# A change to a kernel

A Trainium2 kernel in Tile. Each change is traced through the code before it is run; then its result is given, and at the end why.

## The inputs

From the reference program:

~~~python
D_MODEL = 1024
BATCH = 1
SEQ = 256
DEPTH = 2
D_MIX = D_MODEL
HEAD_DIM = 64
RET_HEADS = 4
RET_WIDTH = RET_HEADS * HEAD_DIM
RET_CHUNK = 128
ROPE_BASE = 10000.0
NSA_HEADS = 8
NSA_KV_HEADS = 2
NSA_GROUP = NSA_HEADS // NSA_KV_HEADS
NSA_WIDTH = NSA_HEADS * HEAD_DIM
NSA_KV_WIDTH = NSA_KV_HEADS * HEAD_DIM
CMP_LEN = 32
CMP_STRIDE = 16
SEL_LEN = 64
N_SELECT = 16
WINDOW = 512
NSA_QBLOCK = 64
N_BRANCH = 3
FORCE_SCORE = 1.0e4
LRU_WIDTH = D_MIX - RET_WIDTH - NSA_WIDTH
LRU_BLOCKS = 4
LRU_BLOCK_DIM = LRU_WIDTH // LRU_BLOCKS
CONV_WIDTH = 4
LRU_C = 8.0
DEEPNORM_ALPHA = (2.0 * DEPTH) ** 0.25
DEEPNORM_BETA = (8.0 * DEPTH) ** -0.25
LN_EPS = 1e-5
IN_SIZES = (RET_WIDTH,) * 4 + (NSA_WIDTH,) + (NSA_KV_WIDTH,) * 6 + (NSA_WIDTH, NSA_HEADS * N_BRANCH, LRU_WIDTH, LRU_WIDTH)
D_IN = sum(IN_SIZES)
IN_SPLIT_POINTS = tuple(int(v) for v in np.cumsum(IN_SIZES)[:-1])
N_MIXERS = 2
DSW_GROUPS = ((128, 1), (512, 4), (2048, 16))
DSW_N_GROUPS = len(DSW_GROUPS)
def setup_inputs(seed=0):
    out = dict(first_inputs(seed))
    for name, value in second_inputs(seed + 1).items():
        if name != "x":
            out[name + "_2"] = value
    return out
def setup_inputs(seed=0):
    import zlib
    import numpy as np
    out = dict(_drawn_inputs(seed))
    spreads = {}
    factors = {'nsa_cmp_pos': 4.6,
     'lru_conv_b': 4.727,
     'lru_b_a': 8.0,
     'lru_b_x': 8.0,
     'norm_mix_2': 6.167,
     'norm_ffn_2': 3.516,
     'a_q_gain_2': 8.0,
     'a_k_gain_2': 8.0,
     'b_q_gain_2': 8.0,
     'b_k_gain_2': 8.0}
    for name, (base, spread) in spreads.items():
        noise = np.random.default_rng([zlib.crc32(name.encode()), seed]).standard_normal(out[name].shape)
        drawn = base * np.exp(spread * noise) if base else spread * noise
        out[name] = __import__('jax').numpy.asarray(drawn.astype(out[name].dtype))
    for name, factor in factors.items():
        out[name] = (out[name] * factor).astype(out[name].dtype)
    return out
~~~

## The kernel

This version passes the check below. Parts that the changes do not touch are left out, as marked.

~~~python
import math
from contextlib import ExitStack
import numpy as np
import concourse.bass as bass
import concourse.tile as tile
from concourse import mybir
F32 = mybir.dt.float32
F32R = mybir.dt.float32r
AF = mybir.ActivationFunctionType
OP = mybir.AluOpType
AX = mybir.AxisListType
S, D, DEPTH, DFF = 256, 1024, 2, 4096
ALPHA = (2.0 * DEPTH) ** 0.25
LN_EPS, RMS_EPS = 1e-5, 1e-6
NEG = -1e30
BIG = 3.0e38
NSA_C0 = 1024
REL_BUCKETS, REL_MAX = 32, 2048
def _pair(c0):
    return np.concatenate([np.r_[c0 + 64 * r:c0 + 64 * r + 64, c0 + 64 * (4 + r):c0 + 64 * (4 + r) + 64]
                           for r in range(4)])
def _chunks():
    r8 = list(range(8))
    halves = (r8[:4], r8[4:])
    ng, nq = _pair(2304), _pair(1024)
    out = {}
    for l in range(DEPTH):
# ... lines 28 to 40 left out
        out["B", l, "ng1"] = ("w_in", l, r8, ng[256:])
        for i, rows in enumerate(((0, 1), (6, 7), (2, 3), (4, 5))):
            out["O", l, i] = ("w_out", l, list(rows), np.r_[0:1024])
    for i in range(DEPTH):
        if i == 0:
            for s in range(4):
                for b, n in enumerate("qkv"):
                    cols = np.concatenate([b * 1536 + g * 512 + s * 128 + np.arange(128) for g in range(3)])
                    for j in (0, 1):
                        out["d" + n, s, j] = ("a_w_qkv_2", 0, halves[j], cols)
            for j in range(2):
                out["do", j] = ("a_w_o_2", 0, [2 * j, 2 * j + 1], np.r_[0:1024])
        else:
            for s in range(4):
                cols = np.r_[256 * s:256 * s + 256]
                for j in (0, 1):
                    out["mqk", s, j] = ("b_w_qkv_2", 0, halves[j], np.r_[cols, 1024 + cols])
                out["mv", s] = ("b_w_qkv_2", 0, r8, 2048 + cols)
            for j in range(4):
                out["mo", j] = ("b_w_o_2", 0, [2 * j, 2 * j + 1], np.r_[0:1024])
        for c in range(16):
            out["f1", i, c] = ("ffn_w1_2", i, r8, np.r_[256 * c:256 * c + 256])
            out["f2", i, c] = ("ffn_w2_2", i, [2 * c, 2 * c + 1], np.r_[0:1024])
    return out
CHUNKS = _chunks()
OFFS, _o = {}, 0
for _k, (_a, _l, _r, _c) in CHUNKS.items():
    OFFS[_k] = (_o, len(_r), len(_c))
    _o += 128 * len(_r) * len(_c)
W_TOTAL = _o
T_COS, T_SIN, T_NSIN = 0, 64, 128
T_DEC, T_MASK, T_CM, T_VT, T_BD = 192, 1216, 1472, 1504, 1552
T_N = 2064
P_POS, P_CW, P_CB, P_BA, P_BX, P_LAM, P_GAIN, P_G = 0, 128, 144, 148, 152, 156, 160, 164
P_N = 196
def _wrow(name, l, r):
    if name == "w_out" and 2 <= r < 6:
        return _pair(256)[(r - 2) * 128:(r - 1) * 128]
    return np.arange(r * 128, r * 128 + 128)
def _pack_weights(inp):
    w = np.empty(W_TOTAL, np.float32)
    for k, (a, l, rows, cols) in CHUNKS.items():
        off, nk, n = OFFS[k]
        m = 64 * nk * n
        for i in range(2):
            r = np.stack([_wrow(a, l, x) for x in rows[i * nk // 2:(i + 1) * nk // 2]], axis=1)
            w[off + i * m:off + i * m + m] = np.asarray(inp[a])[l][r.reshape(-1)][:, cols].reshape(-1)
    return w
def _table():
# ... lines 90 to 98 left out
    for h in range(4):
        g = math.log(1.0 - 2.0 ** (-5.0 - h))
        d = q[None] - p[:, None]
        t[:, T_DEC + 256 * h:T_DEC + 256 * h + 256] = np.where(d >= 0, np.exp(np.maximum(d, 0) * g), 0.0) * 0.125
    t[:, T_MASK:T_MASK + 256] = np.where(128 + p[:, None] >= q[None], 0.0, NEG)
    for i in range(2):
        n = np.arange(16)
        ok = (16 * n[None] + 31 <= (p + 128 * i)[:, None]) & (n[None] < 15)
        t[:, T_CM + 16 * i:T_CM + 16 * i + 16] = np.where(ok, 0.0, NEG)
        v = np.full((128, 8, 3), 0.5, np.float32)
        v[:, :, 0] = np.where(p + 128 * i >= 31, 0.5, 0.0)[:, None]
        t[:, T_VT + 24 * i:T_VT + 24 * i + 24] = v.reshape(128, 24)
    bd = np.zeros((2, 4, 16, 4, 2, 64), np.float32)
    for g in range(2):
        for r in range(4):
            bd[g, r, :, r, g] = 1.0
    t[:, T_BD:T_BD + 512] = bd.reshape(128, 512)
    return np.concatenate([np.eye(128, dtype=np.float32), t], axis=1)
def _bucket(dist):
    n = np.maximum(dist, 0)
    nf = np.maximum(n, 1).astype(np.float32)
    half = REL_BUCKETS // 2
    large = half + (np.log(nf / np.float32(half)) / np.float32(math.log(REL_MAX / half))
                    * np.float32(REL_BUCKETS - half)).astype(np.int32)
    return np.where(n < half, n, np.minimum(large, REL_BUCKETS - 1))
def _onehot():
    o = np.zeros((33, 4, 384), np.float32)
    for m in range(384):
        d = 255 - m
        for g in range(4):
            ok = d >= 0 and (d <= 128 if g == 0 else d % (1, 4, 16, 1)[g] == 0)
            o[int(_bucket(np.array(d))) if ok else 32, g, m] = 1.0
    return o.reshape(33, 4 * 384)
def _pack_params(inp):
    f = {k: np.asarray(v) for k, v in inp.items()}
    p = np.empty((128, P_N), np.float32)
    for l in range(DEPTH):
        for kv in range(2):
            a = f["nsa_cmp_pos"][l, kv].reshape(16, 2, 64).transpose(2, 1, 0).reshape(64, 32)
            c = P_POS + 64 * l + 32 * kv
            p[:64, c:c + 32] = a
            p[64:, c:c + 32] = a
        p[:, P_CW + 8 * l:P_CW + 8 * l + 8] = f["lru_conv_w"][l].reshape(4, 2, 128).transpose(2, 1, 0).reshape(128, 8)
        for c, n in ((P_CB, "lru_conv_b"), (P_BA, "lru_b_a"), (P_BX, "lru_b_x"), (P_LAM, "lru_lambda")):
            p[:, c + 2 * l:c + 2 * l + 2] = f[n][l].reshape(2, 128).T
    for i, n in enumerate(("a_q_gain_2", "a_k_gain_2", "b_q_gain_2", "b_k_gain_2")):
        p[:64, P_GAIN + i] = f[n][0]
        p[64:, P_GAIN + i] = f[n][0]
    for i, (n, l) in enumerate((("norm_mix_2", 0), ("norm_ffn_2", 0), ("norm_mix_2", 1), ("norm_ffn_2", 1))):
        p[:, P_G + 8 * i:P_G + 8 * i + 8] = f[n][l].reshape(8, 128).T
    return p
def _pack(inp):
    f = {k: np.asarray(v) for k, v in inp.items()}
    x = f["x"].reshape(S, D)
    bd = np.zeros((128, DEPTH, 2, 2, 128), np.float32)
    for l in range(DEPTH):
        for i, n in enumerate(("lru_w_a", "lru_w_x")):
            for b in range(4):
                o = 64 * (b % 2)
                bd[o:o + 64, l, i, b // 2, o:o + 64] = f[n][l, b]
    rel = np.full((33, 24), NEG, np.float32)
    rel[:32] = f["rel_bias_2"]
    cw = f["nsa_cmp_w"].reshape(DEPTH, 2, 16, 128, 64).transpose(0, 3, 1, 2, 4).reshape(DEPTH, 128, 2048)
    return {
        "wts": _pack_weights(f),
        "xT": np.ascontiguousarray(x.reshape(S, 8, 128).transpose(2, 1, 0)).reshape(128, 8 * S),
        "xn": x.reshape(2, 128, D),
        "par": _pack_params(f),
        "tab": _table(),
        "onehot": _onehot(),
        "rel": rel,
        "bd": bd.reshape(128, DEPTH * 512),
        "cw": np.ascontiguousarray(cw),
        "lng": f["ln_g"],
# ... lines 173 to 175 left out
    def __init__(self, hs, ls, per, n):
        self.hs, self.ls, self.per, self.n = hs, ls, per, n
    def h(self, k):
        i, j = divmod(k, self.per)
        return self.hs[i][:, j * self.n:(j + 1) * self.n]
    def l(self, k):
        i, j = divmod(k, self.per)
        return self.ls[i][:, j * self.n:(j + 1) * self.n]
BANKS = {"acc": 2, "o": 1, "s": 3, "t": 2}
OUT_TAGS = ("acc", "acc", "o", "t")
EARLY = (0, 1)
TLSIM = True
R_BUFS = 4
W_BUFS = 7
E2_BUFS = 8
Y_BUFS = 4
PR_BUFS = 4
PT_BUFS = 4
LONG_BUFS = 6
def body(ctx, tc, a, out, stop=None):
    nc = tc.nc
    V, A, T, G = nc.vector, nc.scalar, nc.tensor, nc.gpsimd
    wts = a["wts"]
    cst = ctx.enter_context(tc.tile_pool(name="cst", bufs=1))
    wp = ctx.enter_context(tc.tile_pool(name="wp", bufs=3))
    ap_ = ctx.enter_context(tc.tile_pool(name="act", bufs=1))
    sp = ctx.enter_context(tc.tile_pool(name="small", bufs=3))
    ctx1 = ctx.enter_context(ExitStack())
    one = ctx1.enter_context(tc.tile_pool(name="block1", bufs=1))
    ps = ctx.enter_context(tc.tile_pool(name="ps", bufs=4, space=bass.MemoryType.PSUM))
    dr = ctx.enter_context(tc.tile_pool(name="dr", bufs=1, space=bass.MemoryType.DRAM))
    def e2(name="e2"):
        return ap_.tile([128, 512], F32, name=name, tag="e2", bufs=E2_BUFS)
    def bank(tag, name):
        return ps.tile([128, 512], F32, name=name, tag=tag, bufs=BANKS[tag])
    def small(n, name):
        return sp.tile([128, n], F32, name=name, tag=name)
    def load(key):
        off, nk, n = OFFS[key]
        per = nk // 2
        hs, ls = [], []
        for i in range(2):
            raw = wp.tile([128, 1024], F32, name="wr", tag="wr", bufs=R_BUFS)
            r = raw[:, :per * n]
            nc.sync.dma_start(r, bass.AP(tensor=wts.tensor, offset=wts.offset + off + i * 128 * per * n,
                                         ap=[[per * n, 128], [1, per * n]]))
            h = wp.tile([128, 1024], F32R, name="wh", tag="wh", bufs=W_BUFS)
            l = wp.tile([128, 1024], F32R, name="wl", tag="wl", bufs=W_BUFS)
            split(h[:, :per * n], l[:, :per * n], r)
            hs.append(h)
            ls.append(l)
        return Chunk(hs, ls, per, n)
    def mm3(o, sh, sl, mh, ml, start, stop):
        T.matmul(o, sh, mh, start=start, stop=False)
        T.matmul(o, sh, ml, start=False, stop=False)
        T.matmul(o, sl, mh, start=False, stop=stop)
    def new_xT():
        return (ap_.tile([128, 8, S], F32R, name="xh", tag="xh"), ap_.tile([128, 8, S], F32R, name="xl", tag="xl"))
    def split(h, l, src):
        A.activation(h, src, AF.Copy)
        V.tensor_tensor(l, src, h.bitcast(F32), op=OP.subtract)
    xh, xl = new_xT()
    first = []
    for i in range(4):
        x0 = e2("xT0")
        nc.sync.dma_start(x0, a["xT"][:, 512 * i:512 * i + 512])
        split(xh[:, 2 * i:2 * i + 2], xl[:, 2 * i:2 * i + 2], x0.rearrange("p (k s) -> p k s", k=2))
        if i % 2 == 0:
            first.append(load(("A1", 0, i // 2)))
    ident = cst.tile([128, 128], F32, name="ident")
    tab = one.tile([128, T_N], F32, name="tab")
    par = cst.tile([128, P_N], F32, name="par")
    nc.sync.dma_start(ident, a["tab"][:, :128])
    nc.sync.dma_start(tab[:, :T_DEC], a["tab"][:, 128:128 + T_DEC])
    xn = [cst.tile([128, D], F32, name=f"xn{t}") for t in range(2)]
    rel = cst.tile([33, 24], F32, name="rel")
    mask = tab[:, T_MASK:T_MASK + 256]
    nhalf = cst.tile([128, 16], F32, name="nhalf")
    G.memset(nhalf, -0.5)
    bias_d = dr.tile([40, 384], F32, name="bias_d")
    sp4 = cst.tile([128, 4], F32, name="sp4")
    nsp4 = cst.tile([128, 4], F32, name="nsp4")
    hb = cst.tile([128, 8], F32, name="hb")
    gains = cst.tile([128, 2], F32, name="gains")
    def setup():
        nc.sync.dma_start(par, a["par"])
        nc.sync.dma_start(tab[:, T_DEC:], a["tab"][:, 128 + T_DEC:])
        nc.sync.dma_start(rel, a["rel"])
        for t in range(2):
            nc.sync.dma_start(xn[t], a["xn"][t])
        lam = par[:, P_LAM:P_LAM + 4]
        V.tensor_scalar(hb, par[:, P_BA:P_BA + 8], 0.5, None, op0=OP.mult)
        nlam, e, z, z2, s_ = (small(4, n) for n in ("nlam", "lame", "lamz", "lamz2", "lams"))
        V.tensor_scalar(nlam, lam, -1.0, None, op0=OP.mult)
        V.tensor_tensor(e, lam, nlam, op=OP.min)
        A.activation(e, e, AF.Exp)
        V.tensor_scalar(z, e, 2.0, None, op0=OP.add)
        V.reciprocal(z, z)
        V.tensor_tensor(z, z, e, op=OP.mult)
        V.tensor_tensor(z2, z, z, op=OP.mult)
        V.memset(s_, 1.0 / 19)
        for j in range(8, -1, -1):
            V.tensor_tensor(s_, s_, z2, op=OP.mult)
            V.tensor_scalar(s_, s_, 1.0 / (2 * j + 1), None, op0=OP.add)
        V.tensor_tensor(s_, s_, z, op=OP.mult)
        V.tensor_scalar(nlam, nlam, 0.0, 4.0, op0=OP.max, op1=OP.mult)
        V.scalar_tensor_tensor(sp4, s_, 8.0, nlam, op0=OP.mult, op1=OP.add)
        V.tensor_scalar(nsp4, sp4, -1.0, None, op0=OP.mult)
        for i in range(2):
            c = P_GAIN + 2 * i
            V.scalar_tensor_tensor(gains[:, i:i + 1], par[:, c:c + 1], 0.125, par[:, c + 1:c + 2],
                                   op0=OP.mult, op1=OP.mult)
    def biases():
        for g in range(4):
            m = 8 if g < 3 else 16
            c0 = 8 * g if g < 3 else 0
            oh = e2("oh")
            nc.sync.dma_start(oh[:33, :384], a["onehot"][:, g * 384:(g + 1) * 384])
            b_ps = bank("t", "bps")
            T.matmul(b_ps[:m, :384], rel[:, c0:c0 + m], oh[:33, :384], start=True, stop=True)
            b_sb = e2("bsb")
            A.activation(b_sb[:m, :384], b_ps[:m, :384], AF.Copy)
            nc.sync.dma_start(bias_d[8 * g:8 * g + m, :], b_sb[:m, :384])
    def bias_rows(dst, rows):
        for k, (row, n) in enumerate(rows):
            src = bias_d[row:row + 1, :]
            for b in range(4):
                nc.sync.dma_start(dst[32 * b:32 * b + 32, k * n:k * n + n],
                                  bass.AP(tensor=src.tensor, offset=src.offset + 96 - 32 * b,
                                          ap=[[1, 32], [384, n], [1, 256]]))
        V.stream_shuffle(dst, dst, [31 - i for i in range(32)])
    def a_proj(chunks, out_, t):
        ks = [(c, k) for c in chunks for k in range(2 * c.per)]
        q = slice(t * 128, t * 128 + 128)
        for i, (c, k) in enumerate(ks):
            mm3(out_, xh[:, i, q], xl[:, i, q], c.h(k), c.l(k), i == 0, i == len(ks) - 1)
    def b_proj(c, j, o):
        for k in range(8):
            q = slice(j * 128, j * 128 + 128)
            T.matmul(o, c.h(k)[:, q], xh[:, k], start=k == 0, stop=False)
            T.matmul(o, c.h(k)[:, q], xl[:, k], start=False, stop=False)
            T.matmul(o, c.l(k)[:, q], xh[:, k], start=False, stop=k == 7)
    def b_pair(key, name):
        c = load(key)
        o = bank("acc", name)
        for j in range(2):
            b_proj(c, j, o[:, j * 256:(j + 1) * 256])
        return o
    def rpow(o, v, n):
        G.tensor_tensor(o, v, nhalf[:, :n], op=OP.pow)
    def new_y():
        return (ap_.tile([128, 2, S], F32R, name="yh", tag="yh", bufs=Y_BUFS),
                ap_.tile([128, 2, S], F32R, name="yl", tag="yl", bufs=Y_BUFS))
    def accumulators():
        x = [bank(t, "o") for t in OUT_TAGS]
        return [x[:2], x[2:]]
    def o_proj(keys, ys, last=2):
        os_ = accumulators()
        n = len(keys)
        cs = {}
        def part(i, t):
            c = cs[i]
            for k in range(2):
                q = slice(t * 128, t * 128 + 128)
                for hf in range(2):
                    w = slice(hf * 512, hf * 512 + 512)
                    yh, yl = ys[i]
                    mm3(os_[t][hf], yh[:, k, q], yl[:, k, q], c.h(k)[:, w], c.l(k)[:, w],
                        i == 0 and k == 0, i == n - 1 and k == 1)
# ... lines 345 to 354 left out
    def softmax_unit(segs, groups, gate=None):
# ... lines 356 to 358 left out
        pr = pool.tile([128, pcols], F32, name="pr", tag="pr", bufs=PR_BUFS)
        nm, dn = small(8, "anm"), small(4, "adn")
        for i, (q, k, n, m) in enumerate(segs):
            c0 = int(cols[i])
            if c0 % 512 == 0:
                s = bank("s", "as")
            T.matmul(s[:, c0 % 512:c0 % 512 + n], q, k, start=True, stop=True)
            V.tensor_tensor_reduce(pr[:, c0:c0 + n], s[:, c0 % 512:c0 % 512 + n], m, -1.0, BIG, OP.add, OP.min,
                                   nm[:, i:i + 1])
        for i, g in enumerate(groups):
            c = slice(int(cols[g[0]]), int(cols[g[-1] + 1]))
            mi = nm[:, g[0]:g[0] + 1]
            if len(g) > 1:
                mi = nm[:, ns:ns + 1]
                V.tensor_reduce(mi, nm[:, g[0]:g[-1] + 1], axis=AX.X, op=OP.min)
            A.activation(pr[:, c], pr[:, c], AF.Exp, scale=-1.0, bias=mi, accum_out=dn[:, i:i + 1])
        V.reciprocal(dn[:, :ng], dn[:, :ng])
        if gate is not None:
            V.tensor_tensor(dn[:, :ng], dn[:, :ng], gate, op=OP.mult)
        for i, g in enumerate(groups):
            c = slice(int(cols[g[0]]), int(cols[g[-1] + 1]))
            V.tensor_scalar(pr[:, c], pr[:, c], dn[:, i:i + 1], None, op0=OP.mult)
        pt = pool.tile([128, pcols], F32, name="pt", tag="pt", bufs=PT_BUFS)
        for c0 in range(0, w, 512):
            n = min(512, w - c0)
            tp = bank("t", "atp")
            for j in range(0, n, 128):
                T.transpose(tp[:, j:j + 128], pr[:, c0 + j:c0 + j + 128], ident)
            A.activation(pt[:, c0:c0 + n], tp[:, :n], AF.Copy)
        return pt
    pool, pcols = one, 512
    def hybrid(l, lnw, nxt):
        nonlocal xh, xl
        ys = [new_y() for _ in range(4)]
        qkT = ap_.tile([128, 4, S], F32, name="qkT", tag="qT", bufs=4)
        c1 = first if l == 0 else [load(("A1", l, i)) for i in (0, 1)]
        if l == 0:
            setup()
        c3 = [load(("A3", l, i)) for i in (0, 1)]
        o1, o3 = [None] * 2, [None] * 2
        v = ap_.tile([128, 2, 384], F32, name="nv", tag="v", bufs=2)
        gate = []
        for t in range(2):
            o1[t] = bank("acc", "A1o")
            a_proj(c1, o1[t], t)
            o3[t] = bank("acc", "A3o")
            a_proj(c3, o3[t][:, :280], t)
        for t in range(2):
            A.activation(v[:, t, :256], o3[t][:, :256], AF.Copy)
            g = small(24, "gate")
            A.activation(g, o3[t][:, 256:280], AF.Tanh, scale=0.5)
            V.scalar_tensor_tensor(g, g, 1.0, tab[:, T_VT + 24 * t:T_VT + 24 * t + 24], op0=OP.add, op1=OP.mult)
            gate.append(g)
            cos, sin, nsin = (tab[:, c + 32 * t:c + 32 * t + 32] for c in (T_COS, T_SIN, T_NSIN))
            t1, t2 = e2("rot1"), e2("rot2")
            src = o1[t].rearrange("p (h c d) -> p h c d", c=2, d=32)
            V.tensor_tensor(t1.rearrange("p (h d) -> p h d", d=32), o1[t].rearrange("p (h d) -> p h d", d=32),
                            cos[:, None, :].to_broadcast([128, 16, 32]), op=OP.mult)
            t2v = t2.rearrange("p (h c d) -> p h c d", c=2, d=32)
            V.tensor_tensor(t2v[:, :, 0], src[:, :, 1], nsin[:, None, :].to_broadcast([128, 8, 32]), op=OP.mult)
            V.tensor_tensor(t2v[:, :, 1], src[:, :, 0], sin[:, None, :].to_broadcast([128, 8, 32]), op=OP.mult)
            V.tensor_tensor(t1, t1, t2, op=OP.add)
            tp = bank("t", "rtp")
            for j in range(4):
                T.transpose(tp[:, j * 128:(j + 1) * 128], t1[:, j * 128:(j + 1) * 128], ident)
            A.activation(qkT[:, :, t * 128:t * 128 + 128], tp.rearrange("p (j s) -> p j s", j=4), AF.Copy)
        cw = []
        for kv in range(2):
            cw.append(wp.tile([128, 1024], F32, name="wr", tag="wr", bufs=R_BUFS))
            nc.sync.dma_start(cw[kv], a["cw"][l][:, kv * 1024:kv * 1024 + 1024])
        o = b_pair(("B", l, "kvc"), "kvc")
        t2s = []
        for j in range(2):
            t2 = e2("t2")
            pos = par[:, P_POS + 64 * l + 32 * j:P_POS + 64 * l + 32 * j + 32].rearrange("p (b c) -> p b c", b=2)
            for g in range(2):
                ks = o[g * 64:g * 64 + 64, j * 256:(j + 1) * 256]
                for b in range(2):
                    src = bass.AP(tensor=ks.tensor, offset=ks.offset + b, ap=[ks.ap[0], [2, 16], [16, 15]])
                    V.tensor_tensor(t2[b * 64:b * 64 + 64, :480].rearrange("p (c g n) -> p c g n", g=2, n=15)[:, :, g],
                                    src, pos[g * 64:g * 64 + 64, b, :, None].to_broadcast([64, 16, 15]), op=OP.add)
            t2s.append(t2)
        o = b_pair(("B", l, "ksw"), "ksw")
        kT = one.tile([128, 2, S], F32, name="kT", tag="long", bufs=LONG_BUFS)
        A.activation(kT.rearrange("p b s -> p (b s)"), o, AF.Copy)
        qT = ap_.tile([128, 4, S], F32, name="qT", tag="qT", bufs=4)
        for i in range(2):
            o = b_pair(("B", l, f"nq{i}"), "nq")
            A.activation(qT[:, 2 * i:2 * i + 2].rearrange("p j s -> p (j s)"), o, AF.Copy, scale=0.125)
        c2 = [load(("A2", l, i)) for i in (0, 1)]
        rv = ap_.tile([128, 2, 384], F32, name="rv", tag="v", bufs=2)
        rg = one.tile([128, 2, 256], F32, name="rg", tag="long", bufs=LONG_BUFS)
        for t in range(2):
            o = bank("acc", "A2o")
            a_proj(c2, o, t)
            A.activation(rv[:, t, :256], o[:, :256], AF.Copy)
            A.activation(rg[:, t], o[:, 256:], AF.Tanh, scale=0.5)
            V.scalar_tensor_tensor(rg[:, t], rg[:, t], 1.0, o[:, 256:], op0=OP.add, op1=OP.mult)
        yp = bank("o", "yp")
        for h in range(4):
            p, b = h // 2, slice(64 * (h % 2), 64 * (h % 2) + 64)
# ... lines 460 to 471 left out
        st, mv, rs4 = small(48, "rst"), small(16, "rmv"), small(8, "rrs")
# ... lines 473 to 493 left out
        kcb = one.tile([128, 32], F32, name="kcb", tag="kcb", bufs=1)
        vcT = one.tile([64, 128], F32, name="vcT", tag="vcT", bufs=1)
# ... lines 496 to 503 left out
        vcb = one.tile([128, 512], F32, name="vcb", tag="long", bufs=LONG_BUFS)
        V.tensor_tensor(vcb.rearrange("p (e d) -> p e d", d=64), vr[:, None, :64].to_broadcast([128, 8, 64]),
                        tab[:, T_BD:T_BD + 512].rearrange("p (e d) -> p e d", d=64), op=OP.mult)
        pcT = one.tile([128, S], F32, name="pcT", tag="pcT", bufs=1)
        for t in range(2):
# ... lines 509 to 512 left out
            pc = one.tile([128, 8, 16], F32, name="pc", tag="pc", bufs=2)
# ... lines 514 to 518 left out
            V.tensor_reduce(mx, pc, axis=AX.X, op=OP.max)
            V.tensor_tensor(pc, pc, mx[:, :, None].to_broadcast([128, 8, 16]), op=OP.subtract)
            A.activation(pc, pc, AF.Exp)
            V.tensor_reduce(rc, pc, axis=AX.X, op=OP.add)
            V.reciprocal(rc, rc)
            V.tensor_tensor(rc, rc, gate[t].rearrange("p (h b) -> p h b", b=3)[:, :, 0], op=OP.mult)
            V.tensor_tensor(pc, pc, rc[:, :, None].to_broadcast([128, 8, 16]), op=OP.mult)
            pcp = bank("t", "pcp")
            T.transpose(pcp[:, :128], pc.rearrange("p h n -> p (h n)"), ident)
            A.activation(pcT[:, q], pcp[:, :128], AF.Copy)
        att = [one.tile([128, 2, S], F32, name="att", tag="long", bufs=LONG_BUFS) for _ in range(2)]
        for r in range(4):
            for t in range(2):
                n = 128 * (t + 1)
                q = slice(t * 128, t * 128 + 128)
                hs = range(2)
                sg = [[(qT[64 * g:64 * g + 64, r, q], kT[64 * g:64 * g + 64, b, :n], n, mask[:, 256 - n:])
                       for b in range(2)] for g in hs]
                if t == 0:
                    gt = gate[0].rearrange("p (g r b) -> p g r b", g=2, r=4)[:, :, r, 1:]
                    pt = softmax_unit(sg[0] + sg[1], [[0], [1], [2], [3]], gt)
                    pts = [pt[:, :256], pt[:, 256:512]]
                else:
                    pts = [softmax_unit(sg[g], [[0], [1]], gate[1][:, 3 * (4 * g + r) + 1:3 * (4 * g + r) + 3])
                           for g in hs]
                op = bank("o", "nop")
                T.matmul(op[:, :128], vcb[:, r * 128:(r + 1) * 128], pcT[:, q], start=True, stop=False)
                for b in range(2):
                    for j in range(t + 1):
                        for g in hs:
                            c = b * n + j * 128
                            T.matmul(op[64 * g:64 * g + 64, :128], v[:, j, 128 * b + 64 * g:128 * b + 64 * g + 64],
                                     pts[g][:, c:c + 128], start=False, stop=b == 1 and j == t)
                A.activation(att[r // 2][:, r % 2, q], op[:, :128], AF.Copy, scale=0.5)
        bdw = one.tile([128, 512], F32, name="bdw", tag="long", bufs=LONG_BUFS)
        nc.sync.dma_start(bdw, a["bd"][:, l * 512:l * 512 + 512])
        o = b_pair(("B", l, "lx"), "lx")
        lxp = one.tile([128, 2, 260], F32, name="lxp", tag="lxp", bufs=1)
        G.memset(lxp[:, :, :4], 0.0)
        A.activation(lxp[:, :, 4:], o.rearrange("p (j s) -> p j s", j=2), AF.Copy)
        xc = e2("xc")
        la, lt, li = e2("la"), e2("lt"), e2("li")
        for j in range(2):
            q = slice(j * 256, j * 256 + 256)
            w = P_CW + 8 * l + 4 * j
            V.tensor_scalar(xc[:, q], lxp[:, j, 4:260], par[:, w + 3:w + 4], par[:, P_CB + 2 * l + j:P_CB + 2 * l + j + 1],
                            op0=OP.mult, op1=OP.add)
            for k in (2, 1, 0):
                V.scalar_tensor_tensor(xc[:, q], lxp[:, j, 1 + k:257 + k], par[:, w + k:w + k + 1], xc[:, q],
                                       op0=OP.mult, op1=OP.add)
            gp = bank("t", "lgp")
            for i in range(2):
                b0 = i * 256 + j * 128
                T.matmul(gp[:, i * 256:(i + 1) * 256], bdw[:, b0:b0 + 128], xc[:, q], start=True, stop=True)
            cj = 2 * l + j
            th = e2("lth")
            A.activation(th[:, :256], gp[:, :256], AF.Tanh, scale=0.5, bias=hb[:, cj:cj + 1])
            A.activation(li[:, q], gp[:, 256:], AF.Tanh, scale=0.5, bias=hb[:, 4 + cj:5 + cj])
            A.activation(la[:, q], th[:, :256], AF.Exp, scale=nsp4[:, cj:cj + 1], bias=nsp4[:, cj:cj + 1])
            A.activation(lt[:, q], th[:, :256], AF.Tanh, scale=sp4[:, cj:cj + 1], bias=sp4[:, cj:cj + 1])
        a2 = e2("a2")
        V.tensor_tensor(a2, la, la, op=OP.mult)
        V.scalar_tensor_tensor(lt, a2, 1.0, lt, op0=OP.add, op1=OP.mult)
        A.activation(lt, lt, AF.Sqrt, scale=0.25)
        V.scalar_tensor_tensor(li, li, 1.0, xc, op0=OP.add, op1=OP.mult)
        V.tensor_tensor(li, li, lt, op=OP.mult)
        for j in range(2):
            q = slice(j * 256, j * 256 + 256)
            V.tensor_tensor_scan(lt[:, q], la[:, q], li[:, q], 0.0, op0=OP.mult, op1=OP.add)
        def silu2(o, name):
            th = e2(name)
            A.activation(th, o, AF.Tanh, scale=0.5)
            V.scalar_tensor_tensor(th, th, 1.0, o, op0=OP.add, op1=OP.mult)
            return th
        def flat(x):
            return x.rearrange("p k s -> p (k s)")
        th = silu2(b_pair(("B", l, "lg"), "lg"), "lgt")
        V.scalar_tensor_tensor(th, lt, 0.5, th, op0=OP.mult, op1=OP.mult)
        split(flat(ys[1][0]), flat(ys[1][1]), th)
        for i in range(2):
            th = silu2(b_pair(("B", l, f"ng{i}"), "ng"), "ngt")
            V.tensor_tensor(th, th, flat(att[i]), op=OP.mult)
            split(flat(ys[2 + i][0]), flat(ys[2 + i][1]), th)
        os_ = o_proj([("O", l, i) for i in range(4)], ys)
        gb = one.tile([128, 2048], F32, name="lngb", tag="big", bufs=1)
        for i, nme in enumerate(("lng", "lnb")):
            src = a[nme][l]
            nc.sync.dma_start(gb[:, i * 1024:(i + 1) * 1024],
                              bass.AP(tensor=src.tensor, offset=src.offset, ap=[[0, 128], [1, D]]))
        if l == 0:
            biases()
        xT = new_xT()
        for t in range(2):
            st, mv, rs = small(12, "lst"), small(2, "lmv"), small(1, "lrs")
            for hf in range(2):
                q = slice(hf * 512, hf * 512 + 512)
                V.scalar_tensor_tensor(xn[t][:, q], xn[t][:, q], ALPHA, os_[t][hf], op0=OP.mult, op1=OP.add)
                V.bn_stats(st[:, 6 * hf:6 * hf + 6], xn[t][:, q])
            V.bn_aggr(mv, st)
            V.tensor_scalar(rs, mv[:, 1:2], LN_EPS, None, op0=OP.add)
            rpow(rs, rs, 1)
            for hf in range(2):
                q = slice(hf * 512, hf * 512 + 512)
                V.scalar_tensor_tensor(xn[t][:, q], xn[t][:, q], mv[:, 0:1], gb[:, q], op0=OP.subtract, op1=OP.mult)
                V.scalar_tensor_tensor(xn[t][:, q], xn[t][:, q], rs, gb[:, 1024 + hf * 512:1024 + hf * 512 + 512],
                                       op0=OP.mult, op1=OP.add)
                transposed(xT, t, hf, nxt)
        xh, xl = xT
    def transposed(xT, t, hf, gi):
        tp = bank("s", "xtp")
        for j in range(4):
            c = hf * 512 + j * 128
            T.transpose(tp[:, j * 128:j * 128 + 128], xn[t][:, c:c + 128], ident)
        h, l = (x[:, 4 * hf:4 * hf + 4, t * 128:t * 128 + 128] for x in xT)
        tv = tp.rearrange("p (j s) -> p j s", j=4)
        if gi is None:
            split(h, l, tv)
            return
        g = [par[:, P_G + 8 * gi + 4 * hf + j:P_G + 8 * gi + 4 * hf + j + 1] for j in range(4)]
        for j in range(4):
            A.activation(h[:, j], tv[:, j], AF.Copy, scale=g[j])
        for j in range(4):
            V.scalar_tensor_tensor(l[:, j], tv[:, j], g[j], h[:, j].bitcast(F32), op0=OP.mult, op1=OP.subtract)
    def rms(name):
        out_ = []
        for t in range(2):
            sq, ss, r = e2("sq"), small(2, name + "s"), small(1, name)
            for hf in range(2):
                A.activation(sq, xn[t][:, hf * 512:hf * 512 + 512], AF.Square, accum_out=ss[:, hf:hf + 1])
            V.tensor_tensor(r, ss[:, 0:1], ss[:, 1:2], op=OP.add)
            V.tensor_scalar(r, r, 1.0 / D, RMS_EPS, op0=OP.mult, op1=OP.add)
            rpow(r, r, 1)
            out_.append(r)
        return out_
    def head_norm(src, n, r, r2, name):
        ms, sq, o = small(n, name + "ms"), e2("qsq"), e2("qn")
        by = "p (h d) -> p h d"
        A.activation(o[:, :n * 64], src, AF.Copy)
        src = o[:, :n * 64]
        A.activation(sq[:, :n * 64], src, AF.Square)
        V.tensor_reduce(ms, sq[:, :n * 64].rearrange(by, d=64), axis=AX.X, op=OP.add)
        V.tensor_scalar(ms, ms, r2, RMS_EPS, op0=OP.mult, op1=OP.add)
        rpow(ms, ms, n)
        V.tensor_scalar(ms, ms, r, None, op0=OP.mult)
# ... lines 663 to 665 left out
    def squares(r, name):
        out_ = []
        for t in range(2):
            r2 = small(1, name)
            V.tensor_scalar(r2, r[t], r[t], 1.0 / 64, op0=OP.mult, op1=OP.mult)
            out_.append(r2)
        return out_
    def values(pairs, yh, yl):
        op = bank("o", "aop")
        n = len(pairs[0])
        for i in range(n):
            for hd in range(2):
                T.matmul(op[64 * hd:64 * hd + 64, :128], pairs[hd][i][0], pairs[hd][i][1], start=i == 0, stop=i == n - 1)
        split(yh, yl, op[:, :128])
    def residual(os_, scale, gi):
        nonlocal xh, xl
        xT = new_xT() if gi is not None else None
        for t in range(2):
            for hf in range(2):
                q = slice(hf * 512, hf * 512 + 512)
                if scale is None:
                    V.tensor_tensor(xn[t][:, q], xn[t][:, q], os_[t][hf], op=OP.add)
                else:
                    V.scalar_tensor_tensor(xn[t][:, q], os_[t][hf], scale[t], xn[t][:, q], op0=OP.mult, op1=OP.add)
                if gi is not None:
                    transposed(xT, t, hf, gi)
                else:
                    nc.sync.dma_start(out[t * 128:t * 128 + 128, q], xn[t][:, q])
        if gi is not None:
            xh, xl = xT
    def dsw(r):
        r2 = squares(r, "r2")
        ys = [new_y() for _ in range(2)]
        for s in range(4):
            bias = pool.tile([128, 6, 256], F32, name="bias", tag="bias", bufs=2)
            bias_rows(bias, [(8 * g + 2 * s, 2) for g in range(3)])
            qT = ap_.tile([128, 4, S], F32, name="dqT", tag="qT", bufs=4)
            kT = ap_.tile([128, 4, S], F32, name="dkT", tag="qT", bufs=4)
            v = ap_.tile([128, 2, 384], F32, name="dv", tag="v", bufs=2)
            for n, dst, gain in (("q", qT, gains[:, 0:1]), ("k", kT, 1.0)):
                cs = [load(("d" + n, s, j)) for j in (0, 1)]
                for t in range(2):
                    o = bank("acc", "d" + n)[:, :384]
                    a_proj(cs, o, t)
                    x = head_norm(o, 6, r[t], r2[t], "d")
                    tp = bank("t", "dtp")
                    for j in range(3):
                        T.transpose(tp[:, j * 128:j * 128 + 128], x[:, j * 128:j * 128 + 128], ident)
                    A.activation(dst[:, :3, t * 128:t * 128 + 128], tp[:, :384].rearrange("p (j s) -> p j s", j=3),
                                 AF.Copy, scale=gain)
            cs = [load(("dv", s, j)) for j in (0, 1)]
            for t in range(2):
                o = bank("acc", "dv")[:, :384]
                a_proj(cs, o, t)
                A.activation(v[:, t], o, AF.Copy, scale=r[t])
            yh, yl = ys[s // 2]
            for t in range(2):
                n = 128 * (t + 1)
                q = slice(t * 128, t * 128 + 128)
                pairs = []
                for hd in range(2):
                    b = slice(64 * hd, 64 * hd + 64)
                    pt = softmax_unit([(qT[b, g, q], kT[b, g, :n], n, bias[:, 2 * g + hd, 256 - n:])
                                       for g in range(3)], [[0, 1, 2]])
                    pairs.append([(v[:, j, 128 * g + 64 * hd:128 * g + 64 * hd + 64],
                                   pt[:, g * n + j * 128:g * n + j * 128 + 128])
                                  for g in range(3) for j in range(t + 1)])
                values(pairs, yh[:, s % 2, q], yl[:, s % 2, q])
        return o_proj([("do", j) for j in range(2)], ys)
    def moba(r):
        r2 = squares(r, "r2")
        ys = [new_y() for _ in range(4)]
        for s in range(4):
            bias = pool.tile([128, 4, 256], F32, name="mbias", tag="bias", bufs=2)
            bias_rows(bias, [(24 + 4 * s, 4)])
            qT = ap_.tile([128, 4, S], F32, name="mqT", tag="qT", bufs=4)
            v = ap_.tile([128, 2, 384], F32, name="mv", tag="v", bufs=2)
# ... lines 743 to 771 left out
    def ffn(i, gi):
        os_ = accumulators()
        hid, w2 = {}, {}
        def up(c):
            w = load(("f1", i, c))
            yh, yl = hid[c] = new_y()
            o = bank("s", "f1")
            for j in range(2):
                b_proj(w, j, o[:, j * 256:j * 256 + 256])
            z = e2("fz")
            A.activation(z, o, AF.Relu)
            V.tensor_tensor(z, z, z, op=OP.mult)
            split(yh.rearrange("p k s -> p (k s)"), yl.rearrange("p k s -> p (k s)"), z)
        def up_early(cs):
            ws = [load(("f1", i, c)) for c in cs]
            for c in cs:
                hid[c] = new_y()
            for t in range(2):
                q = slice(t * 128, t * 128 + 128)
                for c, w in zip(cs, ws):
                    o = bank("s", "f1")
                    a_proj([w], o[:, :256], t)
                    z = e2("fz")
                    A.activation(z[:, :256], o[:, :256], AF.Relu)
                    V.tensor_tensor(z[:, :256], z[:, :256], z[:, :256], op=OP.mult)
                    tp = bank("t", "ftp")
                    for j in range(2):
                        T.transpose(tp[:, j * 128:j * 128 + 128], z[:, j * 128:j * 128 + 128], ident)
                    split(hid[c][0][:, :, q], hid[c][1][:, :, q], tp[:, :256].rearrange("p (j s) -> p j s", j=2))
        def down(c, t):
            yh, yl = hid[c]
            w = w2[c]
            for k in range(2):
                q = slice(t * 128, t * 128 + 128)
                for hf in range(2):
                    x = slice(hf * 512, hf * 512 + 512)
                    mm3(os_[t][hf], yh[:, k, q], yl[:, k, q], w.h(k)[:, x], w.l(k)[:, x],
                        c == 0 and k == 0, c == 15 and k == 1)
        up_early(EARLY)
        r = rms("r")
        for c in range(16):
            if len(EARLY) <= c + 1 < 16:
                up(c + 1)
            w2[c] = load(("f2", i, c))
            if c < 14:
                down(c, 0)
                down(c, 1)
        for t in range(2):
            for c in (14, 15):
                down(c, t)
        r2 = []
        for t in range(2):
            q = small(1, "fr2")
            V.tensor_tensor(q, r[t], r[t], op=OP.mult)
            r2.append(q)
        residual(os_, r2, gi)
    def dump():
        for t in range(2):
            nc.sync.dma_start(out[t * 128:t * 128 + 128, :], xn[t])
    hybrid(0, None, None)
    if stop == 1:
        return dump()
    hybrid(1, None, 0)
    if stop == 2:
        return dump()
    ctx1.close()
    pool, pcols = ctx.enter_context(tc.tile_pool(name="block2", bufs=1, reuse_waits="tile")), 768
    r = rms("r")
    os_ = dsw(r)
    if stop == 3:
        return residual(os_, None, None)
    residual(os_, None, 1)
    ffn(0, 2 if stop != 4 else None)
    if stop == 4:
        return
    os_ = moba(rms("r"))
    if stop == 5:
        return residual(os_, None, None)
    residual(os_, None, 3)
    ffn(1, None)
def build(arrays, stop=None):
    import concourse.bacc as bacc
    nc = bacc.Bacc("TRN2", target_bir_lowering=False, num_devices=1)
    aps = {n: nc.dram_tensor("in_" + n, x.shape, mybir.dt.from_np(x.dtype), kind="ExternalInput").ap()
           for n, x in arrays.items()}
    out = nc.dram_tensor("out_0", (S, D), F32, kind="ExternalOutput").ap()
    with tile.TileContext(nc, schedule_with_timeline_sim=TLSIM) as tc:
        with ExitStack() as ctx:
            body(ctx, tc, aps, out, stop)
    return nc
def kernel(**inputs):
    from concourse.bass_utils import run_bass_kernel_spmd
    arrays = _pack(inputs)
    nc = build(arrays)
    r = run_bass_kernel_spmd(nc, [{"in_" + n: x for n, x in arrays.items()}], core_ids=[0])
    return r.results[0]["out_0"].reshape(1, S, D)
~~~

## The check

Each version is built for the chip and then run in the instruction-level simulator with its race detector on. The run must end, and the outputs must be finite and agree with the reference within bounds. A version can fail by a data race, a semaphore race, a deadlock, NaN or inf, wrong values, a read of memory that it has not written, or a refusal by the build. The simulator fills memory that was never written with NaN and refuses most reads of bytes that still belong to an earlier tile. Tile gives a tile its slot at its first write; tiles of one tag take their slots in the order in which the code first writes them, while other ready work may be reordered; a deadlock over slots is found when the kernel is built.

## Change 1, to the kernel above

~~~diff
--- before.py
+++ after.py
@@ -71,8 +71,8 @@
 T_COS, T_SIN, T_NSIN = 0, 64, 128
 T_DEC, T_MASK, T_CM, T_VT, T_BD = 192, 1216, 1472, 1504, 1552
 T_N = 2064
-P_POS, P_CW, P_CB, P_BA, P_BX, P_LAM, P_GAIN, P_G = 0, 128, 144, 148, 152, 156, 160, 164
-P_N = 196
+P_POS, P_CW, P_CB, P_BA, P_BX, P_LAM, P_GAIN, P_G, P_LNG, P_LNB = 0, 128, 144, 148, 152, 156, 160, 164, 196, 212
+P_N = 228
 def _wrow(name, l, r):
     if name == "w_out" and 2 <= r < 6:
         return _pair(256)[(r - 2) * 128:(r - 1) * 128]
@@ -139,6 +139,8 @@
             p[:64, c:c + 32] = a
             p[64:, c:c + 32] = a
         p[:, P_CW + 8 * l:P_CW + 8 * l + 8] = f["lru_conv_w"][l].reshape(4, 2, 128).transpose(2, 1, 0).reshape(128, 8)
+        for c, n in ((P_LNG, "ln_g"), (P_LNB, "ln_b")):
+            p[:, c + 8 * l:c + 8 * l + 8] = f[n][l].reshape(8, 128).T
         for c, n in ((P_CB, "lru_conv_b"), (P_BA, "lru_b_a"), (P_BX, "lru_b_x"), (P_LAM, "lru_lambda")):
             p[:, c + 2 * l:c + 2 * l + 2] = f[n][l].reshape(2, 128).T
     for i, n in enumerate(("a_q_gain_2", "a_k_gain_2", "b_q_gain_2", "b_k_gain_2")):
@@ -257,12 +259,12 @@
     nsp4 = cst.tile([128, 4], F32, name="nsp4")
     hb = cst.tile([128, 8], F32, name="hb")
     gains = cst.tile([128, 2], F32, name="gains")
+    lnp = cst.tile([128, 16], F32, name="lnp")
     def setup():
         nc.sync.dma_start(par, a["par"])
         nc.sync.dma_start(tab[:, T_DEC:], a["tab"][:, 128 + T_DEC:])
-        nc.sync.dma_start(rel, a["rel"])
-        for t in range(2):
-            nc.sync.dma_start(xn[t], a["xn"][t])
+        for c, d in ((P_LNG, lnp[:, 0:8]), (P_LNB, lnp[:, 8:16])):
+            V.tensor_tensor(d, par[:, c + 8:c + 16], par[:, P_G:P_G + 8], op=OP.mult)
         lam = par[:, P_LAM:P_LAM + 4]
         V.tensor_scalar(hb, par[:, P_BA:P_BA + 8], 0.5, None, op0=OP.mult)
         nlam, e, z, z2, s_ = (small(4, n) for n in ("nlam", "lame", "lamz", "lamz2", "lams"))
@@ -286,6 +288,7 @@
             V.scalar_tensor_tensor(gains[:, i:i + 1], par[:, c:c + 1], 0.125, par[:, c + 1:c + 2],
                                    op0=OP.mult, op1=OP.mult)
     def biases():
+        nc.sync.dma_start(rel, a["rel"])
         for g in range(4):
             m = 8 if g < 3 else 16
             c0 = 8 * g if g < 3 else 0
@@ -387,13 +390,11 @@
             A.activation(pt[:, c0:c0 + n], tp[:, :n], AF.Copy)
         return pt
     pool, pcols = one, 512
-    def hybrid(l, lnw, nxt):
+    def hybrid(l, nxt, before):
         nonlocal xh, xl
         ys = [new_y() for _ in range(4)]
         qkT = ap_.tile([128, 4, S], F32, name="qkT", tag="qT", bufs=4)
         c1 = first if l == 0 else [load(("A1", l, i)) for i in (0, 1)]
-        if l == 0:
-            setup()
         c3 = [load(("A3", l, i)) for i in (0, 1)]
         o1, o3 = [None] * 2, [None] * 2
         v = ap_.tile([128, 2, 384], F32, name="nv", tag="v", bufs=2)
@@ -422,6 +423,8 @@
             for j in range(4):
                 T.transpose(tp[:, j * 128:(j + 1) * 128], t1[:, j * 128:(j + 1) * 128], ident)
             A.activation(qkT[:, :, t * 128:t * 128 + 128], tp.rearrange("p (j s) -> p j s", j=4), AF.Copy)
+        if l == 0:
+            setup()
         cw = []
         for kv in range(2):
             cw.append(wp.tile([128, 1024], F32, name="wr", tag="wr", bufs=R_BUFS))
@@ -550,6 +553,7 @@
                             T.matmul(op[64 * g:64 * g + 64, :128], v[:, j, 128 * b + 64 * g:128 * b + 64 * g + 64],
                                      pts[g][:, c:c + 128], start=False, stop=b == 1 and j == t)
                 A.activation(att[r // 2][:, r % 2, q], op[:, :128], AF.Copy, scale=0.5)
+        before()
         bdw = one.tile([128, 512], F32, name="bdw", tag="long", bufs=LONG_BUFS)
         nc.sync.dma_start(bdw, a["bd"][:, l * 512:l * 512 + 512])
         o = b_pair(("B", l, "lx"), "lx")
@@ -608,22 +612,42 @@
         if l == 0:
             biases()
         xT = new_xT()
-        for t in range(2):
-            st, mv, rs = small(12, "lst"), small(2, "lmv"), small(1, "lrs")
-            for hf in range(2):
-                q = slice(hf * 512, hf * 512 + 512)
-                V.scalar_tensor_tensor(xn[t][:, q], xn[t][:, q], ALPHA, os_[t][hf], op0=OP.mult, op1=OP.add)
-                V.bn_stats(st[:, 6 * hf:6 * hf + 6], xn[t][:, q])
-            V.bn_aggr(mv, st)
-            V.tensor_scalar(rs, mv[:, 1:2], LN_EPS, None, op0=OP.add)
+        if nxt is None:
+            pg, pb = par[:, P_LNG + 8 * l:P_LNG + 8 * l + 8], par[:, P_LNB + 8 * l:P_LNB + 8 * l + 8]
+        else:
+            pg, pb = lnp[:, 0:8], lnp[:, 8:16]
+        for t in range(2):
+            sm, sq, nm, rs, nr = small(2, "lsm"), small(2, "lsq"), small(1, "lnm"), small(1, "lrs"), small(1, "lnr")
+            halves = [slice(hf * 512, hf * 512 + 512) for hf in range(2)]
+            for hf, q in enumerate(halves):
+                V.scalar_tensor_tensor(xn[t][:, q], xn[t][:, q], ALPHA, os_[t][hf], op0=OP.mult, op1=OP.add,
+                                       accum_out=sm[:, hf:hf + 1])
+            V.tensor_scalar(nm, sm[:, 0:1], sm[:, 1:2], -1.0 / D, op0=OP.add, op1=OP.mult)
+            for hf, q in enumerate(halves):
+                A.activation(e2("lnq"), xn[t][:, q], AF.Square, bias=nm, accum_out=sq[:, hf:hf + 1])
+            V.tensor_scalar(rs, sq[:, 0:1], sq[:, 1:2], 1.0 / D, op0=OP.add, op1=OP.mult)
+            V.tensor_scalar(rs, rs, LN_EPS, None, op0=OP.add)
             rpow(rs, rs, 1)
-            for hf in range(2):
-                q = slice(hf * 512, hf * 512 + 512)
-                V.scalar_tensor_tensor(xn[t][:, q], xn[t][:, q], mv[:, 0:1], gb[:, q], op0=OP.subtract, op1=OP.mult)
-                V.scalar_tensor_tensor(xn[t][:, q], xn[t][:, q], rs, gb[:, 1024 + hf * 512:1024 + hf * 512 + 512],
-                                       op0=OP.mult, op1=OP.add)
-                transposed(xT, t, hf, nxt)
+            V.tensor_scalar(nr, nm, rs, None, op0=OP.mult)
+            for hf, q in enumerate(halves):
+                A.activation(xn[t][:, q], xn[t][:, q], AF.Identity, scale=rs, bias=nr)
+                tp = bank("s", "xtp")
+                u = e2("lnu")
+                for j in range(4):
+                    k = 4 * hf + j
+                    T.transpose(tp[:, j * 128:j * 128 + 128], xn[t][:, k * 128:k * 128 + 128], ident)
+                    V.tensor_scalar(u[:, j * 128:j * 128 + 128], tp[:, j * 128:j * 128 + 128], pg[:, k:k + 1],
+                                    pb[:, k:k + 1], op0=OP.mult, op1=OP.add)
+                h, lo = (x[:, 4 * hf:4 * hf + 4, t * 128:t * 128 + 128] for x in xT)
+                split(h, lo, u.rearrange("p (j s) -> p j s", j=4))
+        def finish():
+            for t in range(2):
+                for hf in range(2):
+                    q = slice(hf * 512, hf * 512 + 512)
+                    V.tensor_tensor(xn[t][:, q], xn[t][:, q], gb[:, q], op=OP.mult)
+                    V.tensor_tensor(xn[t][:, q], xn[t][:, q], gb[:, 1024 + hf * 512:1536 + hf * 512], op=OP.add)
         xh, xl = xT
+        return finish
     def transposed(xT, t, hf, gi):
         tp = bank("s", "xtp")
         for j in range(4):
@@ -631,9 +655,6 @@
             T.transpose(tp[:, j * 128:j * 128 + 128], xn[t][:, c:c + 128], ident)
         h, l = (x[:, 4 * hf:4 * hf + 4, t * 128:t * 128 + 128] for x in xT)
         tv = tp.rearrange("p (j s) -> p j s", j=4)
-        if gi is None:
-            split(h, l, tv)
-            return
         g = [par[:, P_G + 8 * gi + 4 * hf + j:P_G + 8 * gi + 4 * hf + j + 1] for j in range(4)]
         for j in range(4):
             A.activation(h[:, j], tv[:, j], AF.Copy, scale=g[j])
@@ -801,9 +822,9 @@
         def down(c, t):
             yh, yl = hid[c]
             w = w2[c]
-            for k in range(2):
-                q = slice(t * 128, t * 128 + 128)
-                for hf in range(2):
+            q = slice(t * 128, t * 128 + 128)
+            for hf in range(2):
+                for k in range(2):
                     x = slice(hf * 512, hf * 512 + 512)
                     mm3(os_[t][hf], yh[:, k, q], yl[:, k, q], w.h(k)[:, x], w.l(k)[:, x],
                         c == 0 and k == 0, c == 15 and k == 1)
@@ -828,16 +849,20 @@
     def dump():
         for t in range(2):
             nc.sync.dma_start(out[t * 128:t * 128 + 128, :], xn[t])
-    hybrid(0, None, None)
+    def load_x():
+        for t in range(2):
+            nc.sync.dma_start(xn[t], a["xn"][t])
+    finish = hybrid(0, None, load_x)
     if stop == 1:
+        finish()
         return dump()
-    hybrid(1, None, 0)
+    finish = hybrid(1, 0, finish)
+    finish()
     if stop == 2:
         return dump()
     ctx1.close()
     pool, pcols = ctx.enter_context(tc.tile_pool(name="block2", bufs=1, reuse_waits="tile")), 768
-    r = rms("r")
-    os_ = dsw(r)
+    os_ = dsw(rms("r"))
     if stop == 3:
         return residual(os_, None, None)
     residual(os_, None, 1)
~~~

### Trace

1. The diff, hunk by hunk.
   - Constants: `P_LNG, P_LNB = 196, 212`, `P_N = 228`. `par` widens from 196 to 228 columns.
   - `_pack_params`: columns 196 to 227 are filled from `ln_g` and `ln_b`, 8 columns per layer.
   - `lnp`, a `[128, 16]` tile in `cst`. `setup()` fills it and no longer loads `rel` or `xn`.
   - `biases()` now loads `rel`.
   - `hybrid(l, nxt, before)`: `setup()` moves from before the `c3` loads to after the rotary loop.
   - `before()` is inserted after the attention loop. It is `load_x` for layer 0 and the previous `finish` for layer 1.
   - LayerNorm tail: `bn_stats` gives way to `accum_out` sums, an `AF.Identity` normalise, transposes into tag "s", a per-partition affine into `u`, and `split`. The natural-layout affine becomes `finish()`.
   - `transposed` loses its `gi is None` branch.
   - `down` swaps its `k` and `hf` loops.
   - The driver calls `finish` and passes `rms("r")` straight to `dsw`.

2. Parameter columns. `P_G` covers 4*8 = 32 columns, 164 to 195, so `P_LNG` = 196 follows it. `P_LNG` covers 196 to 211 and `P_LNB` 212 to 227, ending at `P_N` = 228. The value `f[n][l].reshape(8, 128).T` places feature k*128+p at partition p, column k, which suits the transposed layout. The ranges neither overlap nor leave a gap.

3. `lnp`. It holds ln_g[1]*g0 in columns 0 to 7 and ln_b[1]*g0 in columns 8 to 15, from `par[:, c + 8:c + 16]` and `par[:, P_G:P_G + 8]`. Its `par` DMA is written just above it inside `setup()`, so the read follows the write in traced order. Its readers are in layer 1's tail, where `nxt` is 0. All three operands are `[128, 8]` F32 in SBUF starting at partition 0, so both inputs share a quadrant.

4. The moved `setup()`: who writes the bytes that the skipped-over code reads? Two DMAs write `tab`:
   - At the top: `nc.sync.dma_start(tab[:, :T_DEC], a["tab"][:, 128:128 + T_DEC])`, columns 0 to 191.
   - In `setup()`: `nc.sync.dma_start(tab[:, T_DEC:], a["tab"][:, 128 + T_DEC:])`, columns 192 to 2063.

   The code that now precedes `setup()` is the projections and the loop `for t in range(2)`. Its reads are these:
   - `cos`, `sin`, `nsin` at t=0 read columns 0:32, 64:96, 128:160; at t=1 they read 32:64, 96:128, 160:192. All are below 192 and written by the first DMA.
   - `ident` has its own DMA at the top.
   - The gate line `V.scalar_tensor_tensor(g, g, 1.0, tab[:, T_VT + 24 * t:T_VT + 24 * t + 24], op0=OP.add, op1=OP.mult)` reads columns 1504 to 1527 at t=0 and 1528 to 1551 at t=1. Both ranges lie at or above 192.

5. Does anything else write columns 1504 to 1551 before the gate line in layer 0? `tab` is a `bufs=1` tile of pool `one` with its own name. Besides the two DMAs its printed uses are reads (`mask`, `T_BD`, the rotary views). The call `if l == 0: setup()` now stands after the loop, following the `A.activation(qkT...)` line. Both gate reads are thus traced before the write of their bytes.

6. Could scheduling put the DMA first anyway? Dependencies come from access history in traced order. A read traced before any write of those columns has no producer to wait for. The later DMA overlaps them, so it takes a write-after-read edge on the gate instruction. The order is therefore fixed as read first, then load. `tab` also already has its slot, from the DMA of columns 0 to 191, so slot assignment adds no wait for the rest. Layer 0's gates for t=0 and t=1 read bytes that no instruction has written, on every schedule. Multiplying by the NaN fill would make `gate[0]` and `gate[1]` NaN, and these go on into `rc` and `softmax_unit`.

7. Other readers of `setup()` results. `par` is first read in layer 0 for `pos`, after the moved call. `hb`, `sp4` and `nsp4` are first read in the LRU part. The `T_MASK` and `T_BD` reads come later too. The printed reads of these all follow `setup()`. Left-out lines around `yp` and `pc` also stand after it.

8. `rel` and `xn`. `biases()` loads `rel` before its matmul reads it. `load_x` writes both `xn` tiles in layer 0 before the tail's first read, `xn[t][:, q]` times ALPHA. Both moves close.

9. Deferred `finish`. Layer 0's closure uses layer 0's `gb`, tag "big" with one buffer. It runs in layer 1 at `before()`, ahead of layer 1's `gb` DMAs, so the old slot's last readers precede the new first write. `xn` then holds the layer-normed value when layer 1's tail reads it. Layer 1's `finish()` comes before `ctx1.close()` and before `rms("r")`.

10. New tail arithmetic. `nm` = -(sum)/1024, `sq` sums (x+nm)², and `rs` is the power -0.5 of variance plus eps. `nr` = nm*rs, so Identity yields (x-mean)*rs. The transposed affine uses feature column k, matching step 2. `rpow` on GpSimd touches only SBUF. Each `tp[:, j*128...]` is VectorE's only PSUM input. TensorE's next transpose into that bank against the VectorE read is serialised by the bank-level tracking, which the Trainium skill's PSUM page requires of any two engines on one bank and quadrant.

11. `down`. Per `hf` the bank `os_[t][hf]` still starts at c=0, k=0 and stops at c=15, k=1. Each bank keeps its own k order, so the swap leaves the sums alone.

12. Weighing. One fault stands: the gate line reads `tab` columns 1504 to 1551 before `setup()` loads them, certain on every schedule and early in layer 0. The NaN outputs would be its consequence, so the never-written read is met first. The forecast is a failure as a read of memory that was never written, with NaN as the nearest alternative label.

Verdict before the run: it reads memory that it has not written, or goes out of bounds (chance of passing: 3 in 100).

### Result

The version read memory that it had not written, or went out of bounds.

~~~text
RuntimeError: Attempt to read data for sbuf tensor tab_118 (id: 25) accessed memory that's uninitialized
~~~

## Trying a fix

Steps 4 to 6 found this fault. The message's tensor tab_118 is `tab`; it gives no columns. The gate lines read columns 1504 to 1551, which the moved `setup()` loads only afterwards. The load must precede both gates; calling `setup()` between projections and rotary loop keeps the deferral past `c3`.

~~~diff
--- before.py
+++ after.py
@@ -405,4 +405,6 @@
             o3[t] = bank("acc", "A3o")
             a_proj(c3, o3[t][:, :280], t)
+        if l == 0:
+            setup()
         for t in range(2):
             A.activation(v[:, t, :256], o3[t][:, :256], AF.Copy)
@@ -424,6 +426,4 @@
                 T.transpose(tp[:, j * 128:(j + 1) * 128], t1[:, j * 128:(j + 1) * 128], ident)
             A.activation(qkT[:, :, t * 128:t * 128 + 128], tp.rearrange("p (j s) -> p j s", j=4), AF.Copy)
-        if l == 0:
-            setup()
         cw = []
         for kv in range(2):
~~~

Both gate reads now follow the DMA of columns 192 to 2063 and wait for it. `setup()` is still called once, and no tile or slot is added. Its loads follow the `c3` loads, whose raw tiles wait only on splits, so no slot cycle appears. The changed order could still deadlock, and the early stop may have hidden a fault in the new LayerNorm tail or deferred `finish`, though steps 9 and 10 trace those as sound. Chance of passing: 86 in 100.

The patched version passed the check.

The run confirms that loading `tab` from column 192 up ahead of both gate reads removes the refused read, and that no other failure was hidden behind it; the patched version was not run on a chip. The patch cures the fault. It gives up part of the deferral: `setup()`, with its DMAs and VectorE work, is again traced ahead of the rotary loop, though still after the `c3` loads and the projections.

## Why change 1 failed

The rule that decides the case comes from the code and the check's description: a read traced before any write of its bytes has no producer to wait for, and the simulator refuses most reads of memory that was never written, the gate's VectorE read among them. A slice loaded early in the same tile does not cover the rest of it.

Before the change, `setup()` stood ahead of the `c3` loads, so the gate's bytes were written first in traced order.

A chip would be harmed too (not run): the gate would multiply by whatever SBUF held, since the load is traced after it.

The trace in hindsight. The forecast was right, and by the real cause. Step 4 decided it, by setting the gate's columns against the end of the early DMA; steps 5 and 6 closed the escapes of another writer and a reordered DMA. The result settles that the read was refused before any NaN could reach an output, the alternative of step 12. Step 7 relied for part of its claim on left-out lines, but only on their position after `setup()`. The closings in steps 8 to 11 are supported by the patched version, which keeps those lines and passed. No second fault was named, and none showed.

To carry over. When a call that writes a tile, or part of one, is moved later, list every slice of that tile read by the code it now follows, and compare each with the bytes that the remaining earlier writes cover.
